# A change to a kernel

A Trainium2 kernel in Tile. Each change is traced through the code before it is run; then its result is given, and at the end why.

## The inputs

From the reference program:

~~~python
D_MODEL = 1024
BATCH = 1
SEQ = 256
DEPTH = 2
N_MIXERS = 2
N_NSA_LAYERS = (DEPTH + N_MIXERS - 1) // N_MIXERS
N_SSD_LAYERS = DEPTH // N_MIXERS
NSA_HEADS = 16
NSA_HEAD_DIM = 64
NSA_KV_GROUPS = 4
NSA_HEADS_PER_GROUP = NSA_HEADS // NSA_KV_GROUPS
COMP_BLOCK = 32
COMP_STRIDE = 16
COMP_HIDDEN = 256
SEL_BLOCK = 64
N_SELECT = 16
N_LOCAL_BLOCKS = 2
WINDOW = 512
N_BRANCHES = 3
WIN_Q_BLOCK = 128
SEL_Q_BLOCK = 16
NSA_Q_DIM = NSA_HEADS * NSA_HEAD_DIM
NSA_KV_DIM = NSA_KV_GROUPS * NSA_HEAD_DIM
NSA_PROJ_DIM = NSA_Q_DIM + 2 * N_BRANCHES * NSA_KV_DIM + NSA_HEADS * N_BRANCHES
SSD_EXPAND = 2
SSD_D_INNER = SSD_EXPAND * D_MODEL
SSD_HEAD_DIM = 64
SSD_HEADS = SSD_D_INNER // SSD_HEAD_DIM
SSD_GROUPS = 4
SSD_STATE = 128
SSD_CONV = 4
SSD_CHUNK = 128
SSD_CONV_DIM = SSD_D_INNER + 2 * SSD_GROUPS * SSD_STATE
SSD_PROJ_DIM = SSD_D_INNER + SSD_CONV_DIM + SSD_HEADS
FFN_HIDDEN = 2816
FFN_CONV = 3
RMS_EPS = 1e-6
NEG_INF = -1e30
SEL_FORCE = 1e9
DEPTH_2 = 1
CHUNK = 64
def setup_inputs(seed=0):
    out = dict(first_inputs(seed))
    for name, value in second_inputs(seed + 1).items():
        if name != "x":
            out[name + "_2"] = value
    return out
def setup_inputs(seed=0):
    import zlib
    import numpy as np
    out = dict(_drawn_inputs(seed))
    spreads = {}
    factors = {'ssd_conv_b': 2.93,
     'ssd_d': 3.053,
     'mem_norm_2': 35.19,
     'norm_pre_mix_2': 3.568,
     'norm_post_mix_2': 6.568,
     'norm_pre_ffn_2': 14.532,
     'norm_post_ffn_2': 91.483,
     'gdn_out_norm_2': 75.183}
    for name, (base, spread) in spreads.items():
        noise = np.random.default_rng([zlib.crc32(name.encode()), seed]).standard_normal(out[name].shape)
        drawn = base * np.exp(spread * noise) if base else spread * noise
        out[name] = __import__('jax').numpy.asarray(drawn.astype(out[name].dtype))
    for name, factor in factors.items():
        out[name] = (out[name] * factor).astype(out[name].dtype)
    return out
~~~

## The kernel

This version passes the check below. Parts that the changes do not touch are left out, as marked.

~~~python
from collections import deque
from contextlib import ExitStack, contextmanager
import numpy as np
import concourse.bass as bass
import concourse.bacc as bacc
import concourse.tile as tile
from concourse import mybir
F32 = mybir.dt.float32
F32R = mybir.dt.float32r
BF16 = mybir.dt.bfloat16
AF = mybir.ActivationFunctionType
ALU = mybir.AluOpType
AX = mybir.AxisListType
PSUM = bass.MemoryType.PSUM
P = 128
S = 256
D = 1024
KT = D // P
FFN = 2816
NPAIR = FFN // P
# ... lines 21 to 27 stand in the diff
URGENT = 2000
HOLD = 4
# ... lines 30 to 33 left out
BF = (1.7, 1.8, 2.5, 0.0, 1.5, 1.2, 1.5, 1.3, 1.2, 1.5, 2.5, 1.5, 1.5, 2.5, 1.5, 1.5, 1.5, 1.5)
# ... lines 35 to 37 left out
TAP = 9
# ... lines 39 to 57 left out
    cols, at = [], 0
# ... lines 59 to 70 left out
    same = (i[:, None] // 64 == i[None, :] // 64).astype(np.float32)
# ... lines 72 to 97 left out
PARAM_COLS = {}
DBG = None
def _pack_params(inp):
    cols, at = [], 0
# ... lines 102 to 117 left out
    for layer in range(2):
# ... lines 119 to 148 left out
def _arrays(inp):
    def fm(x):
        return x[0].T.reshape(KT, P, S).transpose(1, 0, 2).reshape(P, KT * S)
    def heads_rows(w):
# ... lines 153 to 158 stand in the diff
    out["nsa_up"] = _up(np.concatenate([w[:, 1024:2560], q], 1))
    out["nsa_gate"] = _tail(w[:, 2560:].reshape(D, 2, 2, 4, 3).transpose(0, 4, 1, 3, 2).reshape(D, 48))
    out["nsa_w1"] = inp["nsa_cmp_w1"][0].reshape(2, 2, 8, P, 256).transpose(0, 1, 3, 2, 4).reshape(4, P, SLAB)
    out["nsa_w2"] = inp["nsa_cmp_w2"][0].reshape(2, 2, P, 64).transpose(2, 0, 1, 3).reshape(P, 256)
    out["nsa_out"] = _down(heads_rows(inp["nsa_w_out"][0]))
    for layer in range(2):
# ... lines 165 to 184 left out
    for _ in a:
        yield
        for _ in range(n):
# ... lines 188 to 193 left out
class X:
    def __init__(self):
        self.hi, self.lo = [], []
        self.r = self.rb = self.tail = None
class Net:
# ... lines 199 to 202 left out
        self.cp = pool("cp", 1)
        self.wp = pool("wp", W_BUFS)
        self.xp = pool("xp", 1)
        self.np_ = pool("np", 2)
        self.pa = pool("pa", 4, space=PSUM)
        self.pb = pool("pb", 2, space=PSUM)
# ... lines 209 to 212 left out
        self.hold = ()
        self.rest = False
        self.pool_lo = 0
        self.lead = 0
        self.before_pool = None
        self.last = self.squared = ()
        self.stage = 0
        self.paces = deque()
    def tail(self, what, n):
        full = [self.cp.tile([P, KT * 48], dt, tag=f"tail{i}", name=self.nm("tail")) for i, dt in enumerate((F32, F32R, F32R))]
        raw, hi, lo = [v[:, :KT * n].rearrange("p (k n) -> p k n", k=KT) for v in full]
        self.nc.sync.dma_start(full[0][:, :KT * n], self.ap[what])
        return raw, hi, lo, full[0]
    def nm(self, s):
        self.n += 1
        return f"{s}_{self.n}"
    def bank(self, kind="b"):
        if kind == "acc":
            return self.pa.tile([P, 512], F32, tag="acc", name=self.nm("acc"))
        return self.pb.tile([P, 512], F32, tag=kind, name=self.nm(kind))
# ... lines 233 to 235 left out
    def pc(self, name, i=0, n=1):
        o, first = PARAM_COLS[name] + i, PARAM_COLS["rest"]
        return self.par0[:, o:o + n] if o < first else self.par[:, o - first:o - first + n]
# ... lines 239 to 245 left out
        one = max(m, n) / 2400 + 0.002 if lhsT.dtype != F32 else 2 * max(m * 2, n * 2) / 2400 + 0.004
        self.pe += one
        self.nc.tensor.matmul(out, lhsT, rhs, start=start, stop=stop, skip_group_check=True)
    def tr(self, out, in_):
        self.pe += 0.107
        n = in_.shape[0]
        self.nc.tensor.transpose(out, in_, self.c("ident", n)[:, :n])
    def add(self, label, gen):
        self.q.append((label, gen))
    def fill(self, us):
        goal = self.pe + us
        while self.q and self.pe < goal:
            self._step()
# ... lines 259 to 270 left out
        before, self.lead = self.lead, lead
# ... lines 272 to 274 left out
    def run(self, gen):
        for _ in gen:
            pass
# ... lines 278 to 284 left out
    def split(self, src, hi, lo, lo_engine=None):
        self.nc.scalar.activation(hi, src, AF.Copy)
        return (lo_engine or self.nc.vector).tensor_sub(lo, src, hi.bitcast(F32))
    def raw(self, name, s):
        raw = self.wp.tile([P, SLAB], F32, tag="raw", name=self.nm("raw"), bufs=RAW_BUFS)
        self.nc.sync.dma_start(raw, self.ap[name][s])
        return raw
# ... lines 292 to 305 stand in the diff
                tail = self.tail(*tail)
        def prepare(k):
            sl = slice(k % 4 * S, k % 4 * S + 2 * S)
            for s in range(2):
                self.split(raws[s][:, k * S:k * S + 2 * S], *(w[:, sl] for w in ws[s][k // 4]))
            if k == 0 and tail is not None:
                self.split(*tail[:3])
        return ws, prepare, tail
    def pair(self):
        return [self.wp.tile([P, 1024], F32R, tag=f"w{e}", name=self.nm(f"w{e}")) for e in ("hi", "lo")]
    def halves(self, raw):
        hi, lo = self.pair()
        self.nlo += 1
        with self.after(*self.hold) as st:
            st.enter_context(self.tc.high_priority(offset=W_AHEAD))
            pool = self.pool_lo and self.nlo % self.pool_lo == 0
            if pool and self.before_pool is not None:
                st.enter_context(self.tc.issue_after(self.before_pool.ins))
            self.split(raw, hi, lo, self.nc.gpsimd if pool else None)
        return hi, lo
    def wk(self, w, k, cs):
        return [t.rearrange("p (k c) -> p k c", k=4)[:, k % 4, cs] for t in w[k // 4]]
    def mm3(self, ps, whi, wlo, xhi, xlo, start, stop):
        self.mm(ps, whi, xhi, start, False)
        self.mm(ps, whi, xlo, False, False)
        self.mm(ps, wlo, xhi, False, stop)
    def up(self, name, s, x, evac, tok=False):
        w = self.slab(name, s)
        ps = self.bank("u")
        for c in range(2):
            cs = slice(c * P, c * P + P)
            out = ps[:, c * S:c * S + S]
            for k in range(KT):
                if tok:
                    self.mm3(out, x.hi[k][:, cs], x.lo[k][:, cs], *self.wk(w, k, slice(0, S)), k == 0, k == KT - 1)
                else:
                    self.mm3(out, *self.wk(w, k, cs), x.hi[k], x.lo[k], k == 0, k == KT - 1)
# ... lines 343 to 358 stand in the diff
                    first and tt == 0, last and tt == 1)
    def rpow(self, ps, gain=1.0, eps=EPS, pool=None):
        nc = self.nc
        pool = pool or self.np_
        ms = pool.tile([P, 2], F32, tag="ms", name=self.nm("ms"))
        self.mean = nc.vector.tensor_scalar(ms, ps[:, :2], eps, None, op0=ALU.add)
        r = pool.tile([P, 2], F32, tag="rs", name=self.nm("rs"), bufs=3)
        self.before_pool = nc.gpsimd.tensor_tensor(r, ms, self.mhalf.to_broadcast([P, 2]), op=ALU.pow)
        if gain != 1.0:
            nc.vector.tensor_scalar(r, r, gain, None, op0=ALU.mult)
        return r
    def warm(self, n):
        ps = self.bank() if n else None
        for _ in range(n):
            self.mm(ps[:, :P], self.ones, self.ones)
    def rbank(self, r):
        pr = self.bank()
        for tt in range(2):
            self.mm(pr[:, tt * P:tt * P + P], r[:, tt:tt + 1].to_broadcast([P, P]), self.c("ident"))
        return pr
    @contextmanager
    def after(self, *instructions):
        with ExitStack() as st:
            for ins in instructions:
                st.enter_context(self.tc.issue_after(ins.ins))
            yield st
    @contextmanager
    def urgent(self):
# ... lines 387 to 453 stand in the diff
            if tail is not None:
                tail = self.tail(*tail)
# ... lines 456 to 486 stand in the diff
                if k == KT - 1:
                    self.hold += (pool,)
            return dve
        def products(k):
            for w, ps, tk in zip(ws, pss, tok):
                for c in range(2):
                    cs = slice(c * P, c * P + P)
                    out = ps[:, c * S:c * S + S]
                    first, last = k == 0 and c == 0, k == KT - 1 and c == 1
                    if tk:
                        self.mm3(out, x.hi[k][:, cs], x.lo[k][:, cs], *self.wk(w, k, slice(0, S)), first, last)
                    else:
                        self.mm3(out, *self.wk(w, k, cs), x.hi[k], x.lo[k], first, last)
# ... lines 500 to 512 left out
        with self.urgent():
            for k in range(KT if left is None else 0):
                first(k)
                if k % 2 == 0:
                    prepare(k)
                self.hold = second(k),
# ... lines 519 to 540 stand in the diff
        with self.urgent():
            nc.scalar.activation(x.rb, pr[:, :S], AF.Copy)
        self.hold = ()
        for e, ps in zip(evacs, pss):
# ... lines 545 to 548 left out
    def scaled(self, pool, ps, rb, tag="p", bufs=2):
# ... lines 550 to 553 left out
    def conv(self, u, p, w, i, taps, bias=None, pool=None):
# ... lines 555 to 563 left out
        for sh in range(1 if pool is None else 2, taps):
            nc.vector.scalar_tensor_tensor(u[:, sh:], p[:, :S - sh], col(taps - 1 - sh), u[:, sh:], op0=ALU.mult, op1=ALU.add)
    def silu2(self, out, u, th):
        self.nc.scalar.activation(th, u, AF.Tanh, scale=0.5)
# ... lines 568 to 570 left out
        t = lambda s: pool.tile([P, n], F32, tag=f"sp{s}", name=self.nm("sp" + s), bufs=1)
        ab, e, z, w, p, o = t("ab"), t("e"), t("z"), t("w"), t("p"), t("o")
        nc.vector.scalar_tensor_tensor(ab, x, -1.0, x, op0=ALU.mult, op1=ALU.max)
        nc.scalar.activation(e, ab, AF.Exp, scale=-1.0)
# ... lines 575 to 585 left out
    def start(self):
        nc = self.nc
# ... lines 588 to 600 stand in the diff
        self.ones_g = mk("ones_g", 1, 1.0 / (4 * 512))
        self.ones_1 = mk("ones_1", 1, 1.0)
        self.ones_h = self.cp.tile([P, 1], F32, tag="ones_h", name="ones_h")
        nc.scalar.activation(self.ones_h, self.ones[:, :1], AF.Copy, scale=1.0 / P)
        self.mhalf = mk("mhalf", 1, -0.5)
# ... lines 606 to 615 left out
    def _fill(self, name, n, v):
# ... lines 617 to 623 stand in the diff
            ys = {}
            def act(j):
                def evac(ps, x):
                    p = self.scaled(fp, ps, x.rb)
# ... lines 628 to 633 left out
                    sg, y, yhi, ylo = t("sg"), t("y"), t("yhi", F32R, 6), t("ylo", F32R, 6)
                    last = nc.scalar.activation(sg, ug, AF.Silu)
                    nc.vector.tensor_mul(y, uv, sg)
                    self.last = last, self.split(y, yhi, ylo)
                    ys[j] = (yhi, ylo)
# ... lines 639 to 656 stand in the diff
                    next(prepare, None)
                self.run(up(j, x))
                if j >= LAG:
# ... lines 660 to 668 stand in the diff
        mm = self.mm
        with self.tc.tile_pool(name="nsa", bufs=1) as ap:
            t = lambda s, shape, dt=F32, b=1: ap.tile(shape, dt, tag=s, name=self.nm(s), bufs=b)
# ... lines 672 to 678 left out
            def blocks(v):
                def evac(ps, x):
                    p = self.scaled(ap, ps, x.rb, "fp", 1)
                    for g in range(4):
                        e = slice(64 * (g % 2), 64 * (g % 2) + 64)
                        q = p[e, g // 2, :].rearrange("p (n m r) -> p r m n", n=16, m=8)
                        for r in range(2):
                            pos = self.pc(f"cpos{v}{r}", 0, 16)
                            for half in range(2):
                                hs = slice(8 * half, 8 * half + 8)
                                nc.vector.tensor_tensor(F[v][64 * r:64 * r + 64, hs, g, :15], q[:, r, :, half:half + 15],
                                                        pos[e, hs, None].to_broadcast([64, 8, 15]), op=ALU.add)
                return evac
# ... lines 692 to 701 left out
            def queries(s):
                def evac(ps, x):
                    for c in range(2):
# ... lines 705 to 711 stand in the diff
            eg, rn, r8 = t("eg", [P, 2, 48]), t("rn", [P, 2]), t("r8", [P, 2])
# ... lines 713 to 716 left out
            for tt in range(2):
                nc.scalar.activation(eg[:, tt], x.tail[:, 64 * tt:64 * tt + 48], AF.Exp, scale=rn[:, tt:tt + 1])
            nc.vector.tensor_scalar(eg, eg, 1.0, None, op0=ALU.add)
# ... lines 720 to 725 stand in the diff
            for gp in range(2):
                nc.vector.memset(kc[gp], 0.0)
# ... lines 728 to 809 left out
            def gather(gp, qt):
# ... lines 811 to 848 left out
                po3 = po.rearrange("p (h q) -> p h q", h=4)
                qs = slice(qt * P, qt * P + P)
                ohi, olo = os[gp]
# ... lines 852 to 868 stand in the diff
            each(0, 1)
# ... lines 870 to 876 left out
            out = project(0)
            for _ in range(NSA_OUT):
# ... lines 879 to 887 stand in the diff
        with self.tc.tile_pool(name="ssd", bufs=1) as sp:
            t = lambda s, shape, dt=F32, b=1: sp.tile(shape, dt, tag=s, name=self.nm(s), bufs=b)
            out = {}
            def convsilu(key, i, b=1):
                def evac(ps, x):
                    p = self.scaled(sp, ps, x.rb)
                    u, o = t("u", [P, 2, S], b=2), t(key if b == 1 else key[0], [P, 2, S], b=b)
                    for c in range(2):
                        self.conv(u[:, c], p[:, c], "scw", i + c, 4, "scb", self.np_.tile([P, S], F32, tag="sq", name=self.nm("tap"), bufs=3) if c < TAP else None)
                    self.silu2(o, u, p)
                    out[key] = o
                return evac
            def gate(key):
                def evac(ps, x):
                    u, o = self.scaled(sp, ps, x.rb), t("z", [P, 2, S], b=4)
                    self.silu2(o, u, t("u", [P, 2, S], b=2))
                    out[key] = o
                return evac
# ... lines 906 to 912 stand in the diff
                xd = t("xd", [P, 64])
                for tt in range(2):
                    nc.vector.scalar_tensor_tensor(xd[:, 32 * tt:32 * tt + 32], x.tail[:, 64 * tt:64 * tt + 32], x.r[:, tt:tt + 1],
                                                   self.pc("sdtb", 0, 32), op0=ALU.mult, op1=ALU.add)
# ... lines 917 to 945 left out
            def products(g):
                B, C = out[f"B{g // 2}"][:, g % 2], out[f"C{g // 2}"][:, g % 2]
                ps = self.bank()
                mm(ps[:, :S], B[:, :P], C)
                mm(ps[:, S:384], B[:, P:], C[:, P:])
                cbg = t("cb", [P, 3 * P], b=2)
                nc.scalar.activation(cbg[:, :S], ps[:, :S], AF.Copy, scale=0.25)
                nc.vector.scalar_tensor_tensor(cbg[:, S:], ps[:, S:384], 0.25, self.c("tri"), op0=ALU.mult, op1=ALU.mult)
# ... lines 954 to 967 stand in the diff
                for e in range(2):
# ... lines 969 to 1016 left out
            for g in range(4):
                xdt = t("xdt", [P, 2, 8, 64], b=2)
                if g == 0:
                    self.add("B1", up(2, x, convsilu("B1", 18)))
                cb[g] = products(g)
                if g < 3:
# ... lines 1023 to 1028 stand in the diff
                with self.tc.high_priority(offset=W_FIRST):
                    ws = [weights(g, 0)]
# ... lines 1031 to 1058 left out
                else:
                    self.fill(SE)
# ... lines 1061 to 1069 stand in the diff
        x = X()
        mt = t("memT", [P, KT, S])
        nc.sync.dma_start(mt, self.ap["memT"].rearrange("p (k s) -> p k s", k=KT))
        tot = t("msum", [P, S])
        def prepare():
# ... lines 1075 to 1108 left out
        up = lambda i: self.up("mem_kv", 2 * tokens + i, x, (values if tokens else keys)(i), tok=tokens)
        self.add("mem", chain(up(0), up(1)))
        return prepare()
    def gdn(self, left):
# ... lines 1113 to 1115 left out
        with self.tc.tile_pool(name="gdn", bufs=1) as gp:
            t = lambda s, shape, dt=F32, b=1: gp.tile(shape, dt, tag=s, name=self.nm(s), bufs=b)
            spare = lambda tag, b, shape=[P, S]: self.np_.tile(shape, F32, tag=tag, name=self.nm("g" + tag), bufs=b)
            kn, qn = t("kn", [P, 8, S]), t("qn", [P, 8, S])
            kg, rw, bv = t("kg", [P, 2, 8, P]), t("rw", [P, 2, 8, P]), {}
            def conv2(o, i):
                def evac(ps, x):
                    p, u = self.scaled(gp, ps, x.rb), t("u", [P, 2, S], b=2)
                    for c in range(2):
                        self.conv(u[:, c], p[:, c], "gcw", i + c, 4, pool=spare("sq", 3) if c < TAPG else None)
                    self.silu2(o() if callable(o) else o, u, p)
# ... lines 1127 to 1145 stand in the diff
                        mm(ps[:, tt * S:tt * S + S], qm[h][:, tt * P:tt * P + P], self.mk[:, h])
                    p3 = ps.rearrange("p (t m) -> p t m", t=2)
                    mx, den = t("mx", [P, 2], b=2), t("den", [P, 2], b=2)
                    nc.vector.tensor_reduce(mx, p3, axis=AX.X, op=ALU.max)
                    nc.vector.scalar_tensor_tensor(mx, mx, -1.0, rsc, op0=ALU.mult, op1=ALU.mult)
                    p = spare("psq", 2, [P, 512]).rearrange("p (t m) -> p t m", t=2)
                    for tt in range(2):
                        nc.scalar.activation(p[:, tt], p3[:, tt], AF.Exp, scale=rsc[:, tt:tt + 1], bias=mx[:, tt:tt + 1],
                                             accum_out=den[:, tt:tt + 1])
# ... lines 1155 to 1158 left out
                def turn(h):
                    pt = self.bank()
                    for k in range(2):
                        for tt in range(2):
                            self.tr(pt[:, k * S + tt * P:k * S + tt * P + P], ps_[h][:, tt, k * P:k * P + P])
                    pts_[h] = t("u", [P, 512], b=2)
                    nc.scalar.activation(pts_[h], pt, AF.Copy)
                def weigh(h):
# ... lines 1167 to 1175 stand in the diff
                    if h < 4:
                        scores(h)
                        yield
# ... lines 1179 to 1352 left out
            T, U = m("et"), m("U")
# ... lines 1354 to 1402 left out
            for tt in range(2):
                for hg in range(2):
                    self.pace()
                    ps = self.bank()
                    for i in range(4):
                        h = 4 * hg + i
# ... lines 1409 to 1414 stand in the diff
            self.need("b3")
            sts = t("et", [P, 2, 4, P])
            pos = {}
            def scan(hg):
                H = [4 * hg + i for i in range(4)]
                for i, h in enumerate(H):
                    po = pos[h] = self.bank("acc")
# ... lines 1422 to 1472 left out
            scan(1)
# ... lines 1474 to 1503 stand in the diff
        net = Net(tc, ctx, ap, out)
        net.start()
        net.stage = STAGES.index(stages[0])
        left = None
        if "nsa" in stages:
            with net.ahead(LEAD_N):
# ... lines 1510 to 1522 stand in the diff
                        if f"ffn{i}" not in stages:
                            with tc.tile_pool(name="mem", bufs=1) as mp:
                                net.run(net.mem_kv(mp, kv, i == 1))
                                net.drain()
# ... lines 1527 to 1539 stand in the diff
def kernel(**inputs):
    from concourse.bass_utils import run_bass_kernel_spmd
    inp = {k: np.asarray(v) for k, v in inputs.items()}
    arrays = _arrays(inp)
# ... lines 1544 to 1547 stand in the diff
~~~

## The check

Each version is built for the chip and then run in the instruction-level simulator with its race detector on. The run must end, and the outputs must be finite and agree with the reference within bounds. A version can fail by a data race, a semaphore race, a deadlock, NaN or inf, wrong values, a read of memory that it has not written, or a refusal by the build. The simulator fills memory that was never written with NaN and refuses most reads of bytes that still belong to an earlier tile. Tile gives a tile its slot at its first write; tiles of one tag take their slots in the order in which the code first writes them, while other ready work may be reordered; a deadlock over slots is found when the kernel is built.

## Change 1, to the kernel above

~~~diff
--- before.py
+++ after.py
@@ -21,7 +21,7 @@
 EPS = 1e-6
 SLAB = 2048
 LAG = 4
-WARM = (3, 4, 16)
+WARM = (4, 8, 16)
 RAW_BUFS = 3
 W_BUFS = 5
 STAGES = ("nsa", "ffn0", "ssd", "ffn1", "gdn", "ffn2")
@@ -153,6 +153,10 @@
         return w.reshape(2, 2, 4, 64, -1).transpose(0, 2, 1, 3, 4).reshape(D, -1)
     out = {"consts": CONSTS, "consts16": _consts16(), "params": _pack_params(inp)}
     out["xT"] = fm(inp["x"])
+    out["xtok"] = inp["x"][0].reshape(2, P, D).transpose(1, 0, 2).reshape(P, 2 * D)
+    posts = [inp["norm_gains"][layer, s] for layer in range(2) for s in (1, 3)]
+    posts += [inp["norm_post_mix_2"][0], inp["norm_post_ffn_2"][0]]
+    out["post_gains"] = np.broadcast_to(np.stack(posts)[:, None, :], (len(posts), P, D))
     out["memT"] = fm(inp["mem_2"])
     w = inp["nsa_w_in"][0]
     q = heads_rows(w[:, :1024].T).T
@@ -292,14 +296,14 @@
     def slab(self, name, s):
         raw = self.raw(name, s)
         return [self.halves(raw[:, c * 1024:c * 1024 + 1024]) for c in range(2)]
-    def first_slabs(self, name, tail):
+    def first_slabs(self, name, tail, src):
         nc = self.nc
         raws = [self.wp.tile([P, SLAB], F32, tag="raw", name=self.nm("raw"), bufs=RAW_BUFS) for _ in range(2)]
         ws = [[self.pair() for _ in range(2)] for _ in range(2)]
         nc.sync.dma_start(self.par0, self.ap["params"][:, :self.par0.shape[1]])
         for k in range(0, KT, 2):
             sl = slice(k * S, k * S + 2 * S)
-            nc.sync.dma_start(self.hx[:, k:k + 2], self.ap["xT"][:, sl].rearrange("p (k s) -> p k s", k=2))
+            nc.sync.dma_start(src[k // 2], self.ap["xT"][:, sl].rearrange("p (k s) -> p k s", k=2))
             for s in range(2):
                 nc.sync.dma_start(raws[s][:, sl], self.ap[name][s][:, sl])
             if k == 0 and tail is not None:
@@ -343,16 +347,13 @@
                 if k % 2:
                     yield
         evac(ps, x)
-    def down(self, w, kk, accs, y, first, last, after=None):
-        whi, wlo = w[kk]
-        for o in range(KT):
-            cs = slice(o * P, o * P + P)
-            self.mm3(accs[o // 2][:, (o % 2) * S:(o % 2) * S + S], whi[:, cs], wlo[:, cs], *y,
-                     first and o % 2 == 0, last and o % 2 == 1)
-            if o % 2:
-                if after is not None:
-                    after(o // 2)
-                yield
+    def down(self, w, accs, y, first, last, tts=(0, 1)):
+        for tt in tts:
+            ts = slice(tt * P, tt * P + P)
+            for half in range(2):
+                cs = slice(512 * half, 512 * half + 512)
+                self.mm3(accs[2 * tt + half], y[0][:, ts], y[1][:, ts], w[0][:, cs], w[1][:, cs], first, last)
+                yield 2 * tt + half
     def stat(self, ps, sq, first, last, ones=None):
         for tt in range(2):
             self.mm(ps[:, tt:tt + 1], sq[:, tt * P:tt * P + P], self.ones_d if ones is None else ones,
@@ -387,67 +388,53 @@
         E = mybir.EngineType
         with self.tc.manual_schedule(engines={E.Activation, E.DVE, E.Pool}), self.tc.high_priority(offset=URGENT):
             yield
-    def post(self, accs):
-        ps = [None]
-        sqs = []
-        def after(j):
-            if ps[0] is None:
-                ps[0] = self.bank()
-                sqs.append(self.np_.tile([P, S], F32, tag="psum", name=self.nm("psum"), bufs=1))
+    def gains(self, pool, tag="gains"):
+        self.gain_row = pool.tile([P, D], F32, tag=tag, name=self.nm("gains"))
+        self.nc.sync.dma_start(self.gain_row, self.ap["post_gains"][self.stage])
+    def leave(self, items, accs):
+        nc = self.nc
+        left = X()
+        left.r = self.np_.tile([P, 2], F32, tag="xr", name=self.nm("xr"))
+        ss, sh, ms, r = [self.np_.tile([P, n], F32, tag=f"post{i}", name=self.nm("post")) for i, n in enumerate((4, 2, 4, 2))]
+        for tt in range(2):
+            for n, (w, y) in enumerate(items):
+                last = n == len(items) - 1
+                for half in self.down(w, accs, y, False, last, (tt,)):
+                    if last:
+                        with self.urgent():
+                            junk = self.np_.tile([P, 512], F32, tag="psq", name=self.nm("psq"), bufs=2)
+                            self.squared = nc.scalar.activation(junk, accs[half], AF.Square, scale=1 / 32, accum_out=ss[:, half:half + 1])
+            one = slice(tt, tt + 1)
             with self.urgent():
-                if j == 3:
-                    for c in range(2):
-                        sqs.append(self.np_.tile([P, S], F32, tag="sq", name=self.nm("psq"), bufs=3))
-                        self.squared = self.nc.scalar.activation(sqs[-1], accs[j][:, c * S:c * S + S], AF.Square),
-                    return
-                sq = self.np_.tile([P, 512], F32, tag="psq", name=self.nm("psq"), bufs=2)
-                self.nc.scalar.activation(sq, accs[j], AF.Square)
-                if j == 0:
-                    self.nc.vector.tensor_add(sqs[0], sq[:, :S], sq[:, S:])
-                for c in range(2 if j else 0):
-                    self.summed = self.nc.vector.tensor_add(sqs[0], sqs[0], sq[:, c * S:c * S + S])
-        def finish():
-            for i in range(3):
-                self.stat(ps[0], sqs[(i + 1) % 3], i == 0, i == 2)
-            return ps[0]
-        return after, finish
-    def leave(self, accs, finish, gain):
-        nc = self.nc
-        t1 = [self.np_.tile([P, S], F32, tag="t1", name=self.nm("t1"), bufs=KT) for _ in range(KT)]
-        def gained(k):
-            nc.vector.tensor_scalar(t1[k], accs[k // 2][:, (k % 2) * S:(k % 2) * S + S], self.pc(gain, k), None, op0=ALU.mult)
-        with self.after(self.summed), self.urgent():
-            for k in range(5):
-                if k == 3:
-                    r = self.rpow(finish())
-                    self.squared += self.mean,
-                gained(k)
-        self.fill(BF[3 * self.stage + 2])
+                t1 = []
+                for half in range(2):
+                    t1.append(self.np_.tile([P, 512], F32, tag="t1", name=self.nm("t1"), bufs=4))
+                    nc.vector.tensor_tensor(t1[half], accs[2 * tt + half], self.gain_row[:, 512 * half:512 * half + 512], op=ALU.mult)
+                nc.vector.scalar_tensor_tensor(ms[:, one], ss[:, 2 * tt:2 * tt + 1], EPS, ss[:, 2 * tt + 1:2 * tt + 2], op0=ALU.add, op1=ALU.add)
+                nc.gpsimd.tensor_tensor(r[:, one], ms[:, one], self.mhalf, op=ALU.pow)
+                for half in range(2):
+                    h = self.h[tt][:, 512 * half:512 * half + 512]
+                    self.added = nc.vector.scalar_tensor_tensor(h, t1[half], r[:, one], h, op0=ALU.mult, op1=ALU.add)
+                    if self.stage == len(STAGES) - 1:
+                        nc.sync.dma_start(self.out[:, D * tt + 512 * half:D * tt + 512 * half + 512], h)
+            def stat(one=one, tt=tt):
+                junk = self.np_.tile([P, D], BF16, tag="psq", name=self.nm("psq"), bufs=2)
+                nc.scalar.activation(junk, self.h[tt], AF.Square, scale=1 / 32, accum_out=sh[:, one])
+                nc.vector.tensor_scalar(ms[:, 2 + tt:3 + tt], sh[:, one], EPS, None, op0=ALU.add)
+                self.before_pool = nc.gpsimd.tensor_tensor(left.r[:, one], ms[:, 2 + tt:3 + tt], self.mhalf, op=ALU.pow)
+            left.stat = stat
+        if self.stage < len(STAGES) - 1:
+            self.fill(BF[3 * self.stage + 2])
         self.covered = len(self.q) > 0
-        self.warm(WARM[0])
-        rb = self.rbank(r)
         self.drain()
-        if not self.covered:
-            self.warm(WARM[1])
         self.stage += 1
-        return t1, rb, gained
-    def add_h(self, k, left):
-        t1, rb, gained = left
-        nc = self.nc
-        mul = lambda j: nc.vector.tensor_tensor(t1[j], t1[j], rb[:, :S], op=ALU.mult)
-        if k == 0:
-            mul(0)
-        if k < KT - 1:
-            mul(k + 1)
-        (nc.gpsimd if k % 2 else nc.vector).tensor_add(self.h[k], self.h[k], t1[k])
-        if 5 <= k + 4 < KT:
-            gained(k + 4)
+        return left
     def enter(self, left, src, gain, name, evacs, tail=None, tok=(False, False), then=None):
         nc = self.nc
         x = X()
         self.nlo = 0
         if left is None:
-            ws, prepare, tail = self.first_slabs(name, tail)
+            ws, prepare, tail = self.first_slabs(name, tail, src)
             self.start_rest()
             self.warm(WARM[2])
         else:
@@ -456,31 +443,38 @@
                 self.split(*tail[:3])
             raws = [self.raw(name, s) for s in range(2)]
             ws = [[], []]
-            for c in range(2):
-                for s in range(2):
-                    last = c * s == 1
-                    if last:
-                        self.hold = self.squared
-                    self.pool_lo = last
-                    with self.urgent() if last and not self.covered else ExitStack():
-                        ws[s].append(self.halves(raws[s][:, c * 1024:c * 1024 + 1024]))
             self.hold = ()
             self.pool_lo = 0
+            quarter = lambda c, s: ws[s].append(self.halves(raws[s][:, c * 1024:c * 1024 + 1024]))
+            for c, s in ((0, 0), (0, 1), (1, 0)):
+                quarter(c, s)
         pss = [self.bank("acc") for _ in range(2)]
-        st = self.bank()
+        if left is None:
+            st = self.bank()
         sqs = []
+        turned = {}
+        def turn(k, tt):
+            if k // 2 not in turned:
+                turned[k // 2] = self.bank()
+            o = k % 2 * S + tt * P
+            self.tr(turned[k // 2][:, o:o + P], self.h[tt][:, k * P:k * P + P])
+        def feature(k):
+            h, l = [self.xp.tile([P, S], F32R, tag=f"x{e}{k}", name=self.nm(f"x{e}")) for e in ("hi", "lo")]
+            x.hi.append(h)
+            x.lo.append(l)
+            ps = turned[k // 2][:, k % 2 * S:k % 2 * S + S]
+            act = nc.scalar.activation(h, ps, AF.Copy, scale=self.pc(gain, k))
+            return act, nc.vector.scalar_tensor_tensor(l, ps, self.pc(gain, k), h.bitcast(F32), op0=ALU.mult, op1=ALU.subtract)
         def first(k):
-            if left is not None:
-                self.add_h(k, left)
             h = self.xp.tile([P, S], F32R, tag=f"xhi{k}", name=self.nm("xhi"))
             x.hi.append(h)
-            return nc.scalar.activation(h, src[k], AF.Copy, scale=self.pc(gain, k))
+            return nc.scalar.activation(h, src[k // 2][:, k % 2], AF.Copy, scale=self.pc(gain, k))
         def second(k):
             l = self.xp.tile([P, S], F32R, tag=f"xlo{k}", name=self.nm("xlo"))
             x.lo.append(l)
-            dve = nc.vector.scalar_tensor_tensor(l, src[k], self.pc(gain, k), x.hi[k].bitcast(F32), op0=ALU.mult, op1=ALU.subtract)
+            dve = nc.vector.scalar_tensor_tensor(l, src[k // 2][:, k % 2], self.pc(gain, k), x.hi[k].bitcast(F32), op0=ALU.mult, op1=ALU.subtract)
             sq = self.np_.tile([P, S], F32, tag="sq" if k else "sqs", name=self.nm("sq"), bufs=3 if k else 1)
-            nc.scalar.activation(sq, src[k], AF.Square)
+            nc.scalar.activation(sq, src[k // 2][:, k % 2], AF.Square)
             sqs.append(sq)
             if k:
                 pool = nc.gpsimd.tensor_add(sqs[0], sqs[0], sq)
@@ -519,22 +513,37 @@
                 products(k)
                 if TAIL_IN and tail is not None:
                     next(rest)
-            for k in range(0 if left is None else KT + 1):
-                if k < KT:
-                    act = first(k)
-                if k:
-                    dve = second(k - 1)
-                    products(k - 1)
+        if left is not None:
+            for k in range(4):
+                turn(k, 0)
+            if not self.covered:
+                self.warm(WARM[1])
+            for k in range(4):
+                turn(k, 1)
+        with self.urgent():
+            for k in range(0 if left is None else KT):
+                new = feature(k)
+                if k == 1:
+                    quarter(1, 1)
+                if k == 3:
+                    left.stat()
+                products(k)
+                if k in (1, 3):
+                    for j in range(4):
+                        turn(k + 3 + j % 2, j // 2)
                 if k == HOLD:
-                    self.hold = act, dve
+                    self.hold = new
         if tail is not None:
             self.add("tail", rest)
         if then is not None:
             then(x)
         self.fill(BF[3 * self.stage])
-        self.stat(st, sqs[0], True, True)
-        with self.urgent():
-            x.r = self.rpow(st)
+        if left is None:
+            self.stat(st, sqs[0], True, True)
+            with self.urgent():
+                x.r = self.rpow(st)
+        else:
+            x.r = left.r
         self.fill(BF[3 * self.stage + 1])
         pr = self.rbank(x.r)
         x.rb = self.np_.tile([P, S], F32, tag="rb", name=self.nm("rb"))
@@ -588,13 +597,13 @@
         n = PARAM_COLS["rest"]
         self.par0 = self.cp.tile([P, n], F32, tag="par0", name="par0")
         self.par = self.cp.tile([P, self.ap["params"].shape[1] - n], F32, tag="par", name="par")
-        hx = self.cp.tile([P, KT, S], F32, tag="h", name="h")
+        h = self.cp.tile([P, 2, D], F32, tag="h", name="h")
         self.cst = self.cp.tile([P, CONSTS.shape[1]], F32, tag="cst", name="cst")
         self.c16 = self.cp.tile([P, 3 * P], BF16, tag="c16", name="c16")
         self.sel32 = self.cp.tile([64, 32], F32R, tag="sel32", name="sel32")
         self.sel8 = self.cp.tile([40, 8], F32R, tag="sel8", name="sel8")
-        self.hx = hx
-        self.h = [hx[:, k, :] for k in range(KT)]
+        self.hfull = h
+        self.h = [h[:, tt] for tt in range(2)]
         mk = lambda name, n, v: self._fill(name, n, v)
         self.ones = mk("ones", P, 1.0)
         self.ones_d = mk("ones_d", 1, 1.0 / D)
@@ -617,7 +626,7 @@
         t = self.cp.tile([P, n], F32, tag=name, name=name)
         self.nc.vector.memset(t, v)
         return t
-    def ffn(self, i, conv, left, gain_pre, gain_post, mem=None):
+    def ffn(self, i, conv, left, gain_pre, mem=None):
         nc = self.nc
         with self.tc.tile_pool(name=f"ffn{i}", bufs=3) as fp:
             t = lambda s, dt=F32, b=2: fp.tile([P, S], dt, tag=s, name=self.nm(s), bufs=b)
@@ -639,18 +648,20 @@
                 return evac
             up = lambda j, x: self.up(f"ffn_up{i}", j, x, act(j))
             wd, accs = [None], []
-            def down(j, after=None):
+            def down(j):
                 if j == 0:
                     accs.extend(self.bank("acc") for _ in range(4))
                 if j % 2 == 0:
                     wd[0] = self.slab(f"ffn_down{i}", j // 2)
-                self.run(self.down(wd[0], j % 2, accs, ys.pop(j), j == 0, j == NPAIR - 1, after))
-            x = self.enter(left, self.h, gain_pre, f"ffn_up{i}", [act(0), act(1)], then=lambda x: self.add("up2", up(2, x)))
+                if j < NPAIR - 2:
+                    self.run(self.down(wd[0][j % 2], accs, ys.pop(j), j == 0, False))
+            x = self.enter(left, None, gain_pre, f"ffn_up{i}", [act(0), act(1)], then=lambda x: self.add("up2", up(2, x)))
             self.pool_lo = POOL_LO
             self.need("up2")
             for j in range(3, NPAIR):
                 if j == POOL_TO:
                     self.pool_lo = 0
+                    self.gains(fp)
                     if mem is not None:
                         prepare = self.mem_kv(fp, mem, i == 1)
                 if j >= POOL_TO and mem is not None:
@@ -660,9 +671,7 @@
                     down(j - LAG)
             for j in range(NPAIR - LAG, NPAIR - 1):
                 down(j)
-            after, finish = self.post(accs)
-            down(NPAIR - 1, after)
-            return self.leave(accs, finish, gain_post)
+            return self.leave([(wd[0][j % 2], ys.pop(j)) for j in (NPAIR - 2, NPAIR - 1)], accs)
     def nsa(self, left):
         nc = self.nc
         self.paces = deque(NF)
@@ -705,7 +714,8 @@
                         nc.scalar.activation(qT[2 * s + c], ps[:, c * S:c * S + S], AF.Copy)
                 return evac
             up = lambda s, x, e, **k: self.up("nsa_up", s, x, e, **k)
-            x = self.enter(left, self.h, "gain00", "nsa_up", [blocks(0), blocks(1)], ("nsa_gate", 48),
+            hx = [t("p1", [P, 2, S], b=8) for _ in range(KT // 2)]
+            x = self.enter(left, hx, "gain00", "nsa_up", [blocks(0), blocks(1)], ("nsa_gate", 48),
                            then=lambda x: self.add("k0", up(2, x, keys(0))))
             nc.sync.dma_start(w2, self.ap["nsa_w2"].rearrange("p (v j d) -> p v j d", v=2, j=2))
             self.need("k0")
@@ -720,6 +730,7 @@
             self.run(up(3, x, values(0), tok=True))
             self.run(up(4, x, keys(1)))
             self.run(up(5, x, values(1), tok=True))
+            nc.sync.dma_start(self.hfull, self.ap["xtok"].rearrange("p (t d) -> p t d", t=2))
             hid = t("hid", [P, 2, 2, 4, 16])
             kc = [t(f"kc{gp}", [P, 32]) for gp in range(2)]
             vc = t("vc", [16, 4, 64])
@@ -852,17 +863,17 @@
                 nc.scalar.activation(ohi[:, :, qs], po3, AF.Copy)
                 nc.vector.tensor_sub(olo[:, :, qs], po3, ohi.bitcast(F32)[:, :, qs])
             accs = []
-            def project(gp, after=None):
+            y = lambda gp, k: (os[gp][0][:, k, :], os[gp][1][:, k, :])
+            def project(gp, n=2):
                 if not accs:
                     accs.extend(self.bank("acc") for _ in range(4))
-                for s in range(2):
+                for s in range(n):
                     w = self.slab("nsa_out", gp * 2 + s)
                     for kk in range(2):
-                        k = 2 * s + kk
-                        yield from self.down(w, kk, accs, (os[gp][0][:, k, :], os[gp][1][:, k, :]), gp + k == 0, gp + k == 4,
-                                             after if k == 3 else None)
+                        yield from self.down(w[kk], accs, y(gp, 2 * s + kk), gp + s + kk == 0, False)
             each = lambda gp, qt: [(scores(gp, qt, hh, e), self.pace()) for hh in range(4) for e in range(2)]
             compressed(0)
+            self.gains(ap, "F0")
             self.add("q3", up(9, x, queries(3)))
             each(0, 0)
             self.add("g00", gather(0, 0))
@@ -879,9 +890,9 @@
                 next(out)
             self.add("g11", between(gather(1, 1), out, 1))
             self.drain()
-            after, finish = self.post(accs)
-            self.run(project(1, after))
-            return self.leave(accs, finish, "gain01")
+            self.run(project(1, 1))
+            w = self.slab("nsa_out", 3)
+            return self.leave([(w[kk], y(1, 2 + kk)) for kk in range(2)], accs)
     def ssd(self, left):
         nc = self.nc
         mm = self.mm
@@ -906,7 +917,7 @@
             up = lambda s, x, e: self.up("ssd_up", s, x, e)
             xs = lambda g, s, x: up(4 + 2 * g + s, x, convsilu(f"x{g}{s}", 4 * g + 2 * s, 4))
             zs = lambda g, s, x: up(12 + 2 * g + s, x, gate(f"z{g}{s}"))
-            x = self.enter(left, self.h, "gain10", "ssd_up", [convsilu("B0", 16), convsilu("C0", 20)], ("ssd_dt", 32),
+            x = self.enter(left, None, "gain10", "ssd_up", [convsilu("B0", 16), convsilu("C0", 20)], ("ssd_dt", 32),
                            then=lambda x: (setattr(self, "pool_lo", POOL_E), self.add("z00", zs(0, 0, x))))
             self.pool_lo = POOL_P
             with self.tc.high_priority(offset=URGENT // 2):
@@ -954,14 +965,13 @@
                 return cbg
             cb = {}
             accs, ys = [], {}
-            def project(g, after=None):
+            def project(g, n=2):
                 if not accs:
                     accs.extend(self.bank("acc") for _ in range(4))
-                for s in range(2):
+                for s in range(n):
                     w = self.slab("ssd_out", 2 * g + s)
                     for kk in range(2):
-                        k = 2 * s + kk
-                        yield from self.down(w, kk, accs, ys[g][k], g + k == 0, g + k == 6, after if g + k == 6 else None)
+                        yield from self.down(w[kk], accs, ys[g][2 * s + kk], g + s + kk == 0, False)
             def weights(g, i):
                 ee = t("ee", [P, 2, 3 * P], b=2)
                 pr = self.bank()
@@ -1023,6 +1033,7 @@
                     for s in range(2):
                         self.add(f"x{g + 1}{s}", xs(g + 1, s, x))
                 if g == 1:
+                    self.gains(sp)
                     self.add("C1", up(3, x, convsilu("C1", 22)))
                 for s in range(g == 0, 2):
                     self.add(f"z{g}{s}", zs(g, s, x))
@@ -1061,9 +1072,9 @@
                     normed(g)
                     self.drain()
             self.pool_lo = 0
-            after, fin = self.post(accs)
-            self.run(project(3, after))
-            return self.leave(accs, fin, "gain11")
+            self.run(project(3, 1))
+            w = self.slab("ssd_out", 7)
+            return self.leave([(w[kk], ys[3][2 + kk]) for kk in range(2)], accs)
     def mem_kv(self, mp, kv, tokens):
         nc = self.nc
         t = lambda s, shape, dt=F32, b=1: mp.tile(shape, dt, tag=s, name=self.nm(s), bufs=b)
@@ -1127,19 +1138,20 @@
                 return evac
             up = lambda s, x, e: self.up("gdn_up", s, x, e)
             two = lambda a, s: a[:, 2 * s:2 * s + 2]
-            x = self.enter(left, self.h, "norm_pre_mix_2", "gdn_up", [conv2(two(kn, 0), 8), conv2(two(kn, 1), 10)], ("gdn_ab", 16),
+            x = self.enter(left, None, "norm_pre_mix_2", "gdn_up", [conv2(two(kn, 0), 8), conv2(two(kn, 1), 10)], ("gdn_ab", 16),
                            then=lambda x: (setattr(self, "pool_lo", POOL_E), self.add("k2", up(2, x, conv2(two(kn, 2), 12)))))
             self.pool_lo = POOL_PG
             self.need("k2")
             qm, ymem, zs = {}, [], []
             def q_mem(s):
                 def evac(ps, x):
+                    both = spare("t1", 4, [P, 2, S])
                     for c in range(2):
-                        qm[2 * s + c] = spare("t1", KT)
+                        qm[2 * s + c] = both[:, c]
                         nc.scalar.activation(qm[2 * s + c], ps[:, c * S:c * S + S], AF.Copy)
                 return evac
             def attention():
-                ps_, pts_ = {}, {}
+                ps_, pts_, yy = {}, {}, [None]
                 def scores(h):
                     ps = self.bank("u" if LATE else "acc")
                     for tt in range(2):
@@ -1167,9 +1179,10 @@
                     po = self.bank()
                     for k in range(2):
                         mm(po[:, :S], self.mv[:, k, h * P:h * P + P], pts_[h][:, k * S:k * S + S], k == 0, k == 1)
-                    yy = spare("t1", KT)
-                    nc.scalar.activation(yy, po[:, :S], AF.Copy)
-                    ymem.append(yy)
+                    if h % 2 == 0:
+                        yy[0] = spare("t1", 4, [P, 2, S])
+                    ymem.append(yy[0][:, h % 2])
+                    nc.scalar.activation(ymem[h], po[:, :S], AF.Copy)
                 rsc = t("rsc", [P, 2])
                 nc.vector.tensor_scalar(rsc, x.r, 128 ** -0.5, None, op0=ALU.mult)
                 for h in range(4 + 2 * ATT):
@@ -1409,6 +1422,7 @@
                         mm(ps[:, i * P:i * P + P], rw[:, tt, h], ub[:, 8 * tt + h])
                     nc.scalar.activation(nw[:, 8 * tt + 4 * hg:8 * tt + 4 * hg + 4], ps.rearrange("p (h d) -> p h d", h=4),
                                          AF.Copy, scale=-1.0)
+            self.gains(gp, "el")
             z = [up(12 + s, x, z_slab(s)) for s in range(4)]
             self.add("z1", chain(z[0], z[1]))
             self.add("z3", between(attention(), chain(z[2], z[3]), 3) if LATE else chain(z[2], z[3]))
@@ -1474,30 +1488,26 @@
             self.drain()
             accs = []
             order = [8, 9, 10, 11, 0, 1, 2, 3, 4, 5, 6, 7]
-            def project(ks, after=None):
+            def prepared(k):
+                if k % 2 == 0:
+                    wd[0] = self.slab("gdn_out", k // 2)
+                hi = self.xp.tile([P, S], F32R, tag=f"xhi{k % KT}", name=self.nm("yhi"))
+                lo = self.xp.tile([P, S], F32R, tag=f"xlo{k % KT}", name=self.nm("ylo"))
+                self.split(ymem[k - 8] if k >= 8 else zs[0][:, k], hi, lo)
+                return wd[0][k % 2], (hi, lo)
+            def project(ks):
                 for k in ks:
-                    if k % 2 == 0:
-                        wd[0] = self.slab("gdn_out", k // 2)
-                    hi = self.xp.tile([P, S], F32R, tag=f"xhi{k % KT}", name=self.nm("yhi"))
-                    lo = self.xp.tile([P, S], F32R, tag=f"xlo{k % KT}", name=self.nm("ylo"))
-                    self.split(ymem[k - 8] if k >= 8 else zs[0][:, k], hi, lo)
+                    w, y = prepared(k)
                     if not accs:
                         accs.extend(self.bank("acc") for _ in range(4))
-                    yield from self.down(wd[0], k % 2, accs, (hi, lo), k == 8, k == 7, after if k == 7 else None)
+                    yield from self.down(w, accs, y, k == 8, False)
             wd = [None]
             self.add("out", project(order[:8]))
             norm(1)
             self.drain()
-            self.run(project(order[8:-1]))
+            self.run(project(order[8:-2]))
             self.pool_lo = 0
-            after, fin = self.post(accs)
-            self.run(project(order[-1:], after))
-            return self.leave(accs, fin, "norm_post_mix_2")
-    def finish(self, left):
-        for k in range(KT):
-            if left is not None:
-                self.add_h(k, left)
-            self.nc.sync.dma_start(self.out[:, k * S:k * S + S], self.h[k])
+            return self.leave([prepared(k) for k in order[-2:]], accs)
 def build(tc, ap, out, stages):
     with ExitStack() as ctx:
         ctx.enter_context(tc.manual_schedule(engines={mybir.EngineType.PE}))
@@ -1510,13 +1520,13 @@
                 left = net.nsa(left)
         with tc.tile_pool(name="kv0", bufs=1) as kv0:
             if "ffn0" in stages:
-                left = net.ffn(0, True, left, "gain02", "gain03", kv0)
+                left = net.ffn(0, True, left, "gain02", kv0)
             if "ssd" in stages:
                 with net.ahead(LEAD_S):
                     left = net.ssd(left)
             with tc.tile_pool(name="kv1", bufs=1) as kv1:
                 if "ffn1" in stages:
-                    left = net.ffn(1, True, left, "gain12", "gain13", kv1)
+                    left = net.ffn(1, True, left, "gain12", kv1)
                 if "gdn" in stages:
                     net.start_rest()
                     for i, kv in enumerate((kv0, kv1)):
@@ -1527,13 +1537,12 @@
                     with net.ahead(LEAD_G):
                         left = net.gdn(left)
         if "ffn2" in stages:
-            left = net.ffn(2, False, left, "norm_pre_ffn_2", "norm_post_ffn_2")
-        net.finish(left)
+            net.ffn(2, False, left, "norm_pre_ffn_2")
 def make(arrays, stages=STAGES):
     nc = bacc.Bacc("TRN2", target_bir_lowering=False, num_devices=1)
     ap = {k: nc.dram_tensor(f"in_{k}_dram", a.shape, mybir.dt.from_np(a.dtype), kind="ExternalInput").ap()
           for k, a in arrays.items()}
-    out = nc.dram_tensor("out_0_dram", (P, KT * S), F32, kind="ExternalOutput").ap()
+    out = nc.dram_tensor("out_0_dram", (P, 2 * D), F32, kind="ExternalOutput").ap()
     with tile.TileContext(nc) as tc:
         build(tc, ap, out, stages)
     return nc
@@ -1544,4 +1553,4 @@
     nc = make(arrays)
     r = run_bass_kernel_spmd(nc, [{f"in_{k}_dram": a for k, a in arrays.items()}], core_ids=[0])
     got = r.results[0]["out_0_dram"]
-    return np.ascontiguousarray(got.reshape(P, KT, S).transpose(2, 1, 0).reshape(1, S, D))
+    return np.ascontiguousarray(got.reshape(P, 2, D).transpose(1, 0, 2).reshape(1, S, D))
~~~

### Trace

1. Hunks in order.
 - `WARM` becomes (4, 8, 16).
 - `_arrays` adds `xtok` and `post_gains` (6, P, D).
 - `first_slabs` loads x into `src[k // 2]`.
 - `down` is turned: token rows by 512 columns, two accs per `tt`.
 - `post`, `add_h` and `finish` go. `gains` is added, and `leave` now does the last two pairs, Square with `accum_out`, the gain multiply, pow, the add into `self.h[tt]`, and a closure `stat`.
 - `enter` gains `turn` (PE transposes of `self.h` into `bank()`, tag "b"), `feature`, a conditional `warm(WARM[1])`, a later `quarter(1, 1)`, and `left.stat()` at k == 3.
 - `start` makes `h` [P, 2, D].
 - The stages pass pairs to `leave` and load a gain row. `t1` becomes 4 slots of 512 floats. gdn's memory tiles share halves of `t1`. The output is (P, 2*D), token-major.

2. Are the new host shapes right? `xtok` becomes [2,P,D] -> [P,2,D] -> [P,2048], and the load views it as "(t d)" with t=2 for `hfull` [P, 2, D], which matches. The posts list has order layer0 s1, s3, layer1 s1, s3, then the two of the second program. Stage numbers 0 to 5 follow nsa, ffn0, ssd, ffn1, gdn, ffn2, so each row matches its stage.

3. `down`: for tt=0, half=1 the bank is accs[1], with stationary y[:, 0:128] and moving w[:, 512:1024]. That is 512 fp32 columns, one 2 KiB bank, the limit the Trainium skill's PSUM page gives. Each bank holds one group. In nsa the start flag is `gp + s + kk == 0`, true only for the first product at gp=0, s=0, kk=0. Later products pass False, so they add. Nothing wrong here.

4. `t1` space: 8 slots of 1024 B become 4 of 2048 B, the same 8192 B. The junk tile [P, 1024] in BF16 is 2048 B, equal to `psq` [P, 512] in F32. `gains` in an ffn pool with bufs=3 may take 12 KiB; the total cannot be formed from the printed lines.

5. `leave`'s engines. ScalarE reads PSUM into SBUF. VectorE multiplies one PSUM input by the SBUF gain row, so a single PSUM input. `nc.gpsimd.tensor_tensor(r[:, one], ms[:, one], self.mhalf, op=ALU.pow)` touches SBUF only. `self.h[tt]` is updated in place at equal addresses. All legal on the pages.

6. Is every column of `left.r` written? For tt=0 the loop defines `stat(one=0:1, tt=0)` and sets `left.stat = stat`; nothing calls it. For tt=1 `left.stat = stat` replaces it. `enter` calls `left.stat()` once, at k == 3, which writes `left.r[:, 1:2]`. Class `X` is printed in full and has no property that would chain calls. So column 0 of each new "xr" tile has no writer. `x.r = left.r` and then `rbank` reads `r[:, 0:1]` for tt=0. That is a certain read of unwritten memory, if the kernel is built at all.

7. Next the PSUM slots in `enter` when `left` is given. `bank()` draws from `pb`, built as `pool("pb", 2, space=PSUM)`, with tag "b": two slots. Tag "u" has its own two and "acc" four, 8 banks in all, so "b" cannot have a third.
 - `for k in range(4): turn(k, 0)`. k=0 allocates `turned[0]` and writes columns 0:128. k=1 writes 256:384 of the same. k=2 allocates `turned[1]`, and k=3 writes it too. Both "b" slots are now taken.
 - `if not self.covered: self.warm(WARM[1])`. `warm(8)` does `ps = self.bank() if n else None`, a third "b" tile, first written by its first matmul.
 - `for k in range(4): turn(k, 1)` writes columns 128:256 and 384:512 of `turned[0]`, then of `turned[1]`.
 - Only afterwards does `feature(k)` read them.

8. Question: can the warm tile get a slot? The oldest holder, `turned[0]`, is released after all its accessors, among them `turn(0, 1)`, `turn(1, 1)`, `feature(0)`, `feature(1)`. The features read 256 columns each, both halves, so they need the tt=1 transposes. Those are PE instructions coded after the warm matmuls.

9. Could the scheduler move `turn(k, 1)` ahead of the warm matmuls? `build` enters `tc.manual_schedule(engines={mybir.EngineType.PE})` for the whole kernel, so PE keeps the written order. Warm waits for the release of `turned[0]`; the release waits for `turn(0, 1)`; `turn(0, 1)` stands behind warm. That is a cycle. `turned[1]` gives no way out, since its accessors `turn(2, 1)` and `turn(3, 1)` also stand behind warm.

10. Is the branch taken? `leave` sets `self.covered = len(self.q) > 0`. In nsa, `self.add("g11", ...)` is followed by `self.drain()`, then `self.run(project(1, 1))`, `self.slab("nsa_out", 3)` and `leave`. The printed bodies of `project`, `down` and `slab` add nothing to `self.q`. `drain`'s body is left out, but its use after `self.add` throughout is to empty the queue, and the test `not self.covered` exists for that case. So `covered` is False on leaving nsa, and ffn0's `enter` issues the 8 warm matmuls. ssd ends with the same shape.

11. Did the earlier code avoid this? There `warm` was called in `leave`, before or after `rbank`, with no half-filled "b" tile whose remaining writes came later than the warm. `enter` then took `st = self.bank()` later. The new place, between the two rounds of `turn`, is what makes the third live tile.

12. The remaining places. At k == 1 the turns of 4 and 5 allocate `turned[2]`, after `feature(0)` and `feature(1)` have read `turned[0]`; nothing later touches that tile, so this closes. At k == 3 `turned[3]` follows `turned[1]` likewise. `pss` takes two "acc" banks, freed once `leave`'s multiplies and squares have read them. `quarter(1, 1)` at k == 1 is written before `products(4)` first reads the second half of the second slab. gdn's `t1` halves: two tiles for `qm` and two for `ymem` fill the four slots, and `leave` asks for `t1` after `scores` has read the `qm` tiles and `prepared(8)` to `prepared(11)` the `ymem` tiles.

13. Ranking. Two faults are certain on the printed lines: the slot cycle at ffn0's entry and the unwritten column of `left.r`. The cycle over "b" slots is found when the kernel is built, before any byte is simulated, so it is met first; the unwritten column would show only in a run. The forecast is a deadlock.

Verdict before the run: it deadlocks (chance of passing: 3 in 100).

### Result

The version deadlocked.

~~~text
DeadlockException: Deadlock detected!
Tile tail_1718_9300 (needed by I-9303, InstDMACopy from kernel.py::228) is waiting for a slot of tag 'tail0' of pool 'cp' (bufs=1); all of that tag's slots are held by tail_807_4362.
Tile raw_458_2355 (needed by I-2356, InstDMACopy from kernel.py::294) is waiting for a slot of tag 'raw' of pool 'wp' (bufs=3); all of that tag's slots are held by raw_383_1970, raw_416_2157, raw_445_2278.
Tile b_394_1995 (needed by I-1996, InstMatmult from kernel.py::252) is waiting for a slot of tag 'b' of pool 'pb' (bufs=2); all of that tag's slots are held by b_392_1989, b_393_1992.
If the tiles on a line above must be live at the same time, raise bufs= for their tag or give some of them another tag.
  line 1553, in kernel: nc = make(arrays)
  line 1546, in make: with tile.TileContext(nc) as tc:
~~~

## Trying a fix

Steps 7 to 9 found it: `b_394` is the tile of `self.warm(WARM[1])`, refused while `b_392` and `b_393`, `turned[0]` and `turned[1]`, hold both slots and await `turn(k, 1)`. The patch takes a free "u" bank. It also repairs step 6, the unwritten column of `left.r`.

~~~diff
--- before.py
+++ after.py
@@ -369,6 +369,6 @@
             nc.vector.tensor_scalar(r, r, gain, None, op0=ALU.mult)
         return r
-    def warm(self, n):
-        ps = self.bank() if n else None
+    def warm(self, n, kind="b"):
+        ps = self.bank(kind) if n else None
         for _ in range(n):
             self.mm(ps[:, :P], self.ones, self.ones)
@@ -395,4 +395,5 @@
         nc = self.nc
         left = X()
+        left.stats = []
         left.r = self.np_.tile([P, 2], F32, tag="xr", name=self.nm("xr"))
         ss, sh, ms, r = [self.np_.tile([P, n], F32, tag=f"post{i}", name=self.nm("post")) for i, n in enumerate((4, 2, 4, 2))]
@@ -423,5 +424,5 @@
                 nc.vector.tensor_scalar(ms[:, 2 + tt:3 + tt], sh[:, one], EPS, None, op0=ALU.add)
                 self.before_pool = nc.gpsimd.tensor_tensor(left.r[:, one], ms[:, 2 + tt:3 + tt], self.mhalf, op=ALU.pow)
-            left.stat = stat
+            left.stats.append(stat)
         if self.stage < len(STAGES) - 1:
             self.fill(BF[3 * self.stage + 2])
@@ -518,5 +519,5 @@
                 turn(k, 0)
             if not self.covered:
-                self.warm(WARM[1])
+                self.warm(WARM[1], "u")
             for k in range(4):
                 turn(k, 1)
@@ -527,5 +528,6 @@
                     quarter(1, 1)
                 if k == 3:
-                    left.stat()
+                    for stat in left.stats:
+                        stat()
                 products(k)
                 if k in (1, 3):
~~~

The warm matmuls no longer need a third "b" slot, and the "u" tiles of the finished stage have their readers written earlier, so the PE order closes. Both `stat` closures now run at k == 3, after both halves of `self.h` are final; their two junk tiles fit the two "psq" slots and both columns of `left.r` are written. What remains is a slot cycle or a race in left-out lines that the first stop hid. Chance of passing: 80 in 100.

The patched version passed the check.

The patched version passed; it was not run on a chip. It cures the slot cycle with the warm matmuls left between the two rounds of `turn`. No run tested the `stats` hunks alone. The forecast's claim about finished "u" readers leans partly on the left-out body of `drain`.

## Why change 1 failed

The deciding rule comes from the code: a tag with `bufs=2` holds two live tiles, a tile keeps its slot until its last accessor, and PE keeps written order under `manual_schedule`. Before the change, the printed calls of `warm`, in `leave` and in the `left is None` branch of `enter`, also took a "b" bank, but none stood between two rounds of writes to "b" tiles.

On a chip. The build stops while the instructions are being ordered, so no program exists and nothing reaches a chip.

The trace in hindsight. The trace reached the real cause: steps 7 to 9 decided it, and the message confirms them. Step 10 rested on the left-out body of `drain`; the waiting warm matmul bears out that the `not self.covered` branch was taken. The second fault, of step 6, holds on the printed lines, but the build stopped before it could show, and no run had it alone. The patched version calls both closures, so both columns of `left.r` are written.

To carry over. When an instruction that first writes a new tile is placed on an engine that keeps the written order, count the live tiles of that tag whose last access is, or waits for, an instruction written behind it on that engine. If they already fill `bufs`, the new tile can never get a slot.
